# A change to a kernel

A Trainium2 kernel in raw Bass. Each change is traced through the code before it is run; then its result is given, and at the end why.

## The inputs

From the reference program:

~~~python
D_MODEL = 4096
BATCH = 1
SEQ = 512
DEPTH = 1
N_MEM = 256
D_MIX = D_MODEL
HEAD_DIM = 128
ATT_WIDTH = D_MIX // 2
ATT_HEADS = ATT_WIDTH // HEAD_DIM
ATT_KV_HEADS = 4
KV_WIDTH = ATT_KV_HEADS * HEAD_DIM
WINDOW = 128
BLOCK = 128
ROPE_THETA = 500000.0
ROT_DIM = HEAD_DIM // 4
LRU_WIDTH = D_MIX // 4
LRU_BLOCKS = 8
LRU_BLOCK_DIM = LRU_WIDTH // LRU_BLOCKS
CONV_WIDTH = 4
CONV_PAD = (2, 1)
LRU_C = 8.0
MEM_HEADS = 4
MEM_WIDTH = D_MIX // 4
MEM_HEAD_DIM = MEM_WIDTH // MEM_HEADS
EPS = 1e-6
SPLIT_WIDTHS = [ATT_WIDTH, KV_WIDTH, KV_WIDTH, LRU_WIDTH, MEM_WIDTH, ATT_WIDTH, LRU_WIDTH, MEM_WIDTH]
IN_WIDTH = sum(SPLIT_WIDTHS)
kernel_name = "hymba_bidir_swa_rglru_memxattn"
_drawn_inputs = setup_inputs
def setup_inputs(seed: int = 0) -> dict:
    key = jax.random.key(seed)
    ks = jax.random.split(key, 20)
    f32 = jnp.float32
    nrm = lambda k, shape, scale: jax.random.normal(k, shape, f32) * scale
    gain = lambda k, shape: 1.0 + 0.1 * jax.random.normal(k, shape, f32)
    u = jax.random.uniform(ks[11], (DEPTH, 2, LRU_WIDTH), f32, 0.9, 0.999)
    a0 = jnp.power(u, 1.0 / LRU_C)
    lam = jnp.log(a0) - jnp.log1p(-a0)
    return {
        "x": nrm(ks[0], (BATCH, SEQ, D_MODEL), 1.0),
        "mem": nrm(ks[1], (BATCH, N_MEM, D_MODEL), 1.0),
        "pre_norm_gain": gain(ks[2], (DEPTH, D_MODEL)),
        "w_in": nrm(ks[3], (DEPTH, D_MODEL, IN_WIDTH), D_MODEL ** -0.5),
        "att_sink": nrm(ks[4], (DEPTH, ATT_HEADS), 0.5),
        "conv_w": nrm(ks[5], (DEPTH, CONV_WIDTH, LRU_WIDTH), CONV_WIDTH ** -0.5),
        "conv_b": nrm(ks[6], (DEPTH, LRU_WIDTH), 0.02),
        "lru_w_a": nrm(ks[7], (DEPTH, 2, LRU_BLOCKS, LRU_BLOCK_DIM, LRU_BLOCK_DIM), LRU_BLOCK_DIM ** -0.5),
        "lru_b_a": nrm(ks[8], (DEPTH, 2, LRU_WIDTH), 0.02),
        "lru_w_x": nrm(ks[9], (DEPTH, 2, LRU_BLOCKS, LRU_BLOCK_DIM, LRU_BLOCK_DIM), LRU_BLOCK_DIM ** -0.5),
        "lru_b_x": nrm(ks[10], (DEPTH, 2, LRU_WIDTH), 0.02),
        "lru_lambda": lam,
        "mem_norm_gain": gain(ks[12], (DEPTH, D_MODEL)),
        "w_mem_kv": nrm(ks[13], (DEPTH, D_MODEL, 2 * MEM_WIDTH), D_MODEL ** -0.5),
        "att_out_gain": gain(ks[14], (DEPTH, ATT_WIDTH)),
        "lru_out_gain": gain(ks[15], (DEPTH, LRU_WIDTH)),
        "mem_out_gain": gain(ks[16], (DEPTH, MEM_WIDTH)),
        "w_out": nrm(ks[17], (DEPTH, D_MIX, D_MODEL), D_MIX ** -0.5),
        "post_norm_gain": gain(ks[18], (DEPTH, D_MODEL)),
    }
def setup_inputs(seed=0):
    import zlib
    import numpy as np
    out = dict(_drawn_inputs(seed))
    spreads = {}
    factors = {'att_sink': 8.0, 'lru_b_a': 38.373, 'lru_b_x': 23.35}
    for name, (base, spread) in spreads.items():
        noise = np.random.default_rng([zlib.crc32(name.encode()), seed]).standard_normal(out[name].shape)
        drawn = base * np.exp(spread * noise) if base else spread * noise
        out[name] = __import__('jax').numpy.asarray(drawn.astype(out[name].dtype))
    for name, factor in factors.items():
        out[name] = (out[name] * factor).astype(out[name].dtype)
    return out
~~~

## The kernel

This version passes the check below. Parts that the changes do not touch are left out, as marked.

~~~python
from contextlib import ExitStack, contextmanager
import numpy as np
import concourse.bass as bass
from concourse import mybir
F32 = mybir.dt.float32
F32R = mybir.dt.float32r
ALU = mybir.AluOpType
ACT = mybir.ActivationFunctionType
AX = mybir.AxisListType
P = 128
D_MODEL = 4096
SEQ = 512
N_MEM = 256
EPS = 1e-6
KT = D_MODEL // P
NT = 4
BW = NT * P
SB = SEQ // P
MB = N_MEM // P
# ... lines 20 to 24 left out
MEM_SCALE = float(MEM_D) ** -0.5
LRU_TILES = 8
LRU_C = 8.0
ROT = 32
MASKED = -1.0e30
FIRST = 1
B_XLRU, B_K, B_V, B_Q, B_QMEM, B_Z, B_OUT, B_END = 4, 6, 7, 8, 12, 14, 22, 30
# ... lines 32 to 35 left out
RING = 4
LEAD = 3
HEAD_AT = (1, 8, 15, 22)
TILE_AT = (0, 16)
MEMHEAD_AT = (1, 8, 15, 22)
# ... lines 41 to 47 stand in the diff
          g_att, g_lru, g_mem, w_out, post_g, rope_cos, rope_sin, band_mask, identity, out):
    ctx = ExitStack()
    with ctx:
        def sem(name):
            return ctx.enter_context(nc.semaphore(name))
        used = {}
        def at(offset, name, shape, dt=F32):
            used[name] = offset + 32 * ((int(np.prod(shape[1:])) + 7) // 8)
            return nc.alloc_sbuf_tensor_at(name, shape, dt, offset=offset)
# ... lines 57 to 64 left out
        HI = 32 * ((nc.sbuf_base + 31) // 32)
        LO = HI + KT * SEQ * 4
# ... lines 67 to 71 left out
        y_hi = at(HI, "y_hi", [P, KT, SEQ], F32R)
        y_lo = at(LO, "y_lo", [P, SB, D_MODEL], F32R)
        mem_rows = at(LO + 2 * D_MODEL * 4, "mem_rows", [P, MB, D_MODEL])
        x_fin = at(HI, "x_fin", [P, SB, D_MODEL])
        o_fin = at(LO, "o_fin", [P, SB, D_MODEL])
        top = nc.sbuf_usable_end
        W = Region(LO + KT * SEQ * 4, top)
        w_raw = W("w_raw", [P, RAW, BW])
        w_hi = W("w_hi", [P, RING, BW], F32R)
        w_lo = W("w_lo", [P, RING, BW], F32R)
# ... lines 82 to 88 stand in the diff
        cdec = W("cdec", [P, 2 * LRU_TILES])
        tiny = W("tiny", [P, 48])
        stage = W("stage", [P, NT, SEQ])
        sq_acc = W("sq_acc", [P, SEQ])
        sq_tmp = W("sq_tmp", [P, SEQ])
        at_side = W.now
        R = Region(at_side, top)
        par_rows = R("par_rows", [P, 2, P])
# ... lines 97 to 103 left out
        R.now = at_side + 20480
        m_rms = R("m_rms", [P, N_MEM])
        w_more = R("w_more", [P, MEM_RAW - RAW, BW])
        R = Region(at_side, top)
        r_bc = R("r_bc", [P, 3, SEQ])
        at_late = R.now
# ... lines 110 to 113 left out
        R = Region(at_mixer, top)
# ... lines 115 to 124 left out
        R = Region(at_mixer, top)
# ... lines 126 to 142 left out
        R = Region(at_late, top)
# ... lines 144 to 153 left out
        mp = R("mp", [P, SB, N_MEM])
        mpt_hi = R("mpt_hi", [P, MB, SEQ], F32R)
        mpt_lo = R("mpt_lo", [P, MB, SEQ], F32R)
        R = Region(at_late, top)
# ... lines 158 to 165 stand in the diff
            return nc.dram_tensor(name, shape, dt, kind="Internal").ap()
        kvT = scratch("kvT", [4 * BW, N_MEM])
        projT = scratch("projT", [10 * BW, SEQ])
        yT = scratch("yT", [D_MODEL, SEQ])
        gT_hi = scratch("gT_hi", [D_MODEL, SEQ])
        gT_lo = scratch("gT_lo", [D_MODEL, SEQ])
        o_rows = scratch("o_rows", [SEQ, D_MODEL])
        raw_in = [sem(f"raw_in{s}") for s in range(MEM_RAW)]
        hi_ready, lo_ready, unit_done = sem("hi_ready"), sem("lo_ready"), sem("unit_done")
        tile_done, act_evac, dve_evac = sem("tile_done"), sem("act_evac"), sem("dve_evac")
        sig_done, z_held = sem("sig_done"), sem("z_held")
        proj_stored, y_stored, g_stored = sem("proj_stored"), sem("y_stored"), sem("g_stored")
        ident_in, const_in, gain_in, par_in = (sem(n) for n in ("ident_in", "const_in", "gain_in", "par_in"))
        par_tr, par_ready = sem("par_tr"), sem("par_ready")
# ... lines 180 to 186 left out
        x_scl, x_trd, x_ev, u_split = (sem(n) for n in ("x_scl", "x_trd", "x_ev", "u_split"))
        swapped, rope_mul, rope_done = sem("swapped"), sem("rope_mul"), sem("rope_done")
        q_in, k_in, v_in = sem("q_in"), sem("k_in"), sem("v_in")
        q_hid, q_lod, k_hid, k_lod = (sem(n) for n in ("q_hid", "q_lod", "k_hid", "k_lod"))
        v_trd, v_hid, v_lod = sem("v_trd"), sem("v_hid"), sem("v_lod")
        scored, row_max, max_neg, sink_diff = (sem(n) for n in ("scored", "row_max", "max_neg", "sink_diff"))
        sink_set = sem("sink_set")
        exped, sink_exp, denom, recip, normed = (sem(n) for n in ("exped", "sink_exp", "denom", "recip", "normed"))
        p_trd, pt_hid, pt_lod, pv_done = (sem(n) for n in ("p_trd", "pt_hid", "pt_lod", "pv_done"))
        y_out, y_sq, y_acc, y_free = sem("y_out"), sem("y_sq"), sem("y_acc"), sem("y_free")
        l_zero, l_xin, l_win, conv = (sem(n) for n in ("l_zero", "l_xin", "l_win", "conv"))
        l_mm, l_sig, l_exp, l_asq, l_ix = (sem(n) for n in ("l_mm", "l_sig", "l_exp", "l_asq", "l_ix"))
        l_neg, l_mult, l_b, l_scan, l_sum = (sem(n) for n in ("l_neg", "l_mult", "l_b", "l_scan", "l_sum"))
# ... lines 200 to 202 left out
        m_scored, m_max, m_neg, m_exp, m_rec, m_norm = (
            sem(n) for n in ("m_scored", "m_max", "m_neg", "m_exp", "m_rec", "m_norm"))
        mp_trd, mp_hid, mp_lod, m_pv = (sem(n) for n in ("mp_trd", "mp_hid", "mp_lod", "m_pv"))
        r_sum, r_sqrt, r_ready = sem("r_sum"), sem("r_sqrt"), sem("r_ready")
# ... lines 207 to 214 stand in the diff
        block = ctx.enter_context(nc.Block())
        def f32(ap):
            return ap.bitcast(F32)
        def u_lo_tile(k):
# ... lines 219 to 224 stand in the diff
            if mem or (isinstance(B, int) and B < B_MEM_END):
                i = k % MEM_RAW
                return (w_raw[:, i, :] if i < RAW else w_more[:, i - RAW, :]), raw_in[i], \
                    16 * (KT // MEM_RAW * B + k // MEM_RAW + 1)
            before = B_MEM_END * KT // MEM_RAW
            return w_raw[:, k % RAW, :], raw_in[k % RAW], \
                16 * (KT // RAW * B + (before - B_MEM_END * KT // RAW + k // RAW + 1))
        def start_counts(eng, *sems):
            for s in sems:
                eng.sem_inc(s, FIRST)
        GATED = B_OUT - B_Z
        @block.sync
        def _(sp):
            half = D_MODEL // 2
            rows = lambda v: v.rearrange("a (t p) -> (a t) p", p=P)
            def mem_load(c):
                sp.dma_start(mem_rows[:, :, c * 512:(c + 1) * 512],
                             mem[0, :, c * 512:(c + 1) * 512].rearrange("(b p) n -> p b n", p=P)).then_inc(mem_in[c % 4], 16)
# ... lines 243 to 249 stand in the diff
                cols = slice(h * half, (h + 1) * half)
                sp.dma_start(x_rows[:, b, cols], x[0, b * P:(b + 1) * P, cols]).then_inc(xrow_in[b], 16)
            def weights(B, k, src, mem=False):
                place, loaded, _ = raw_slot(B, k, mem)
                if mem or (isinstance(B, int) and 32 * B + k < 32 * B_MEM_END + RAW):
                    if not (isinstance(B, int) and 32 * B + k < MEM_RAW):
                        sp.wait_ge(lo_ready, 32 * B + k - MEM_RAW + 1)
                else:
                    sp.wait_ge(lo_ready, 32 * B + k - RAW + 1)
                sp.dma_start(place, src).then_inc(loaded, 16)
            def w_block(B, mat, col, at_unit=None, mem=False):
                for k in range(KT):
                    if at_unit and mem:
                        at_unit(k)
                    weights(B, k, mat[0, k * P:(k + 1) * P, bass.ds(col * BW, BW)], mem)
                    if at_unit and not mem:
                        at_unit(k)
# ... lines 267 to 301 left out
                def go(k):
                    for i, s in enumerate(TILE_AT):
                        if k == s:
                            t = (B - B_LRU) * 2 + i
                            sp.wait_ge(l_zero, 2)
                            sp.wait_ge(proj_stored, 64 * B - 64)
                            sp.wait_ge(conv, FIRST + 4 * t)
                            sp.dma_start(l_in[:, 2:2 + SEQ], projT[bass.ds(t * P, P), :]).then_inc(l_xin, 16)
                            sp.wait_ge(l_mm, FIRST + 4 * t)
                            for which, w in enumerate((w_a, w_x)):
                                sp.dma_start(l_w[:, which, :, :],
                                             w[0, :, bass.ds(t, 1), :, :].rearrange("d t c e -> c (d t) e"))\
                                  .then_inc(l_win, 16)
# ... lines 315 to 320 left out
                def go(k):
                    g = B - B_ATT
                    if k == 0:
                        sp.wait_ge(proj_stored, 64 * B_Q)
                        sp.wait_ge(conv, FIRST + 4 * LRU_TILES)
                        sp.wait_ge(l_mm, FIRST + 4 * LRU_TILES)
                        sp.wait_ge(l_ix, FIRST + 2 * LRU_TILES)
                        sp.wait_ge(scored, FIRST + 16 * g)
                        sp.dma_start(k_raw[:, :], projT[bass.ds(g * P + 2 * BW, P), :]).then_inc(k_in, 16)
                    for i, s in enumerate(HEAD_AT):
                        if k == (1 if i == 0 else HEAD_AT[i - 1] + 9):
                            if i == 0:
                                sp.wait_ge(proj_stored, 64 * B - 64)
                            sp.wait_ge(scored, FIRST + 16 * g + 4 * i)
                            sp.dma_start(q_raw[:, :], projT[bass.ds(g * BW + (4 * BW + i * P), P), :])\
                              .then_inc(q_in, 16)
                    if k == 3:
                        sp.wait_ge(pv_done, FIRST + 4 * g)
                        sp.dma_start(v_raw[:, :], projT[bass.ds(g * P + 3 * BW, P), :]).then_inc(v_in, 16)
# ... lines 340 to 362 left out
            w_block(B_MEMATT, w_in, 10, mem_loads)
            def gate_loads(B):
                def go(k):
                    n = k - 9
                    if 0 <= n < NT:
                        if n == 0:
                            sp.wait_ge(y_stored, 16 * 32)
                        sp.wait_ge(g_mul, FIRST + 4 * (B - 15) + n)
                        if not (isinstance(B, int) and B == 15):
                            sp.wait_ge(g_norm, FIRST + 4 * (B - 15))
# ... lines 373 to 404 stand in the diff
                    sp.dma_start(out[0, c * P:(c + 1) * P, h * half:(h + 1) * half],
                                 o_fin[:, c, h * half:(h + 1) * half]).then_inc(stored, 16)
# ... lines 407 to 413 stand in the diff
                for n in range(NT):
                    if k == 0:
                        bank_free(n)
                    cols = slice(n * P, (n + 1) * P)
                    acc = G[n][:, 0:width]
                    pe.matmul(acc, w_hi[:, slot, cols], hi[:, k, :], start=(k == 0), stop=False)
                    pe.matmul(acc, w_hi[:, slot, cols], lo(k), start=False, stop=False)
                    mm = pe.matmul(acc, w_lo[:, slot, cols], hi[:, k, :], start=False, stop=(k == KT - 1))
                    if n == NT - 1:
                        mm.then_inc(unit_done, 1)
                    elif k == KT - 1:
                        mm.then_inc(tile_done, 1)
            def after_copy(B, gated=0):
                done = 2 * (B - gated) - 2
                def wait(n):
                    pe.wait_ge(dve_evac if n % 2 else act_evac, done + n // 2 + 1)
                return wait
            def after_gate(B):
                def wait(n):
                    pe.wait_ge(z_held, 4 * (B - 1 - B_Z) + n + 1)
                return wait
            def gemm(B, hi, lo, width=SEQ, bank_free=None, at_unit=None):
                for k in range(KT):
                    if at_unit:
# ... lines 438 to 445 stand in the diff
                if t % 4 == 0:
                    pe.wait_ge(mem_in[t // 4 % 4], 16 * (t // 16 + 1))
                if t >= 4:
                    pe.wait_ge(m_lod, t - 3)
                elif t == 2:
                    pe.wait_ge(par_ready, 1)
                for b in range(MB):
                    tr = pe.transpose(X[t % 4][:, b * P:(b + 1) * P], mem_rows[:, b, t * P:(t + 1) * P],
                                      ident[:, :])
                tr.then_inc(m_trd, 1)
# ... lines 456 to 458 left out
            def spread_rms(k):
                if k == 1:
# ... lines 461 to 463 left out
                    for b in range(MB):
                        mm = pe.matmul(X[0][:, b * P:(b + 1) * P], ones[:, :], m_diag[:, b, :], start=True, stop=True)
# ... lines 466 to 575 left out
            def mem_attention(k):
# ... lines 577 to 584 left out
                for h, s in enumerate(MEMHEAD_AT):
# ... lines 586 to 613 left out
                    if k == s + 7:
                        pe.wait_ge(m_norm, SB * h + SB)
                        pe.wait_ge(mv_lod, h + 1)
                        for b in range(MB):
                            for i in range(SB):
                                tr = pe.transpose(X[2 + b][:, i * P:(i + 1) * P], mp[:, i, b * P:(b + 1) * P],
                                                  ident[:, :])
                            tr.then_inc(mp_trd, 1)
            def mem_values(h):
                pe.wait_ge(mp_lod, 2 * h + 2)
                pe.wait_ge(m_exp, SB * h + SB)
                for t in range(2):
                    for b in range(MB):
# ... lines 627 to 629 left out
                        mm = pe.matmul(X[t][:, :], mv_lo[:, v], mpt_hi[:, b, :], start=False, stop=(b == MB - 1))
                    mm.then_inc(m_pv, 1)
            gemm(B_MEMATT, u_hi, u_lo_tile, at_unit=mem_attention)
            def mem_norm(k):
                if k == 2:
                    pe.wait_ge(y_acc, FIRST + 32)
                    pe.wait_ge(y_sq, FIRST + 32)
                    out_norm(2, r_bc[:, 2, :], 2)
            gemm(B_Z + 1, u_hi, u_lo_tile, bank_free=after_gate(B_Z + 1), at_unit=mem_norm)
            with pe.Fori(B_Z + 2, B_OUT) as B:
                gemm(B, u_hi, u_lo_tile, bank_free=after_gate(B))
# ... lines 641 to 672 stand in the diff
                if not (isinstance(B, int) and 32 * B + k < RING):
                    act.wait_ge(unit_done, 32 * B + k - RING + 1)
                act.copy(w_hi[:, k % RING, :], raw).then_inc(hi_ready, 1)
            def u_part(k):
                act.wait_ge(x_ev, FIRST + k + 1)
                act.copy(u_hi[:, k, :].rearrange("p (b n) -> p b n", b=SB), x_rows[:, :, k * P:(k + 1) * P])\
                   .then_inc(u_split, 1)
            def evac(B, width=SEQ):
                for n in (0, 2):
                    act.wait_ge(tile_done, 3 * B + n + 1)
                    act.copy(stage[:, n, 0:width], G[n][:, 0:width]).then_inc(act_evac, 1)
            def body(B, side=None, before=None, evacuate=evac):
                for j in range(LEAD, KT + LEAD):
                    b, k = (B, j) if j < KT else (B + 1, j - KT)
                    if before:
                        before(j)
                    if not (isinstance(B, int) and B == B_END - 1 and j >= KT):
                        split(b, k)
                    if side:
                        side(j - LEAD)
                evacuate(B)
            def proj_evac(B, width=SEQ):
                act.wait_ge(proj_stored, 64 * B)
                evac(B, width)
            def m_part(t):
                act.wait_ge(m_trd, t + 1)
# ... lines 699 to 705 stand in the diff
                split(0, k)
            def x_square(q):
                b, c = q // 4, q % 4
                act.wait_ge(xrow_in[b], 32)
                if q:
                    act.wait_ge(x_sq, q)
                act.activation(x_sqs[:, :], x_rows[:, b, c * 1024:(c + 1) * 1024], ACT.Square,
                               accum_out=x_ss[:, b, c:c + 1]).then_inc(x_sq, 1)
            def first_side(t):
                if t == 30:
                    act.wait_ge(m_stat, 20)
                    act.activation(m_rstd[:, :], m_mv[:, :, 1], ACT.Sqrt).then_inc(m_sqrt, 1)
# ... lines 718 to 733 left out
                def go(t):
                    if t % 2 == 1:
                        kt = 16 * (B - 2) + t // 2
                        act.wait_ge(x_trd, FIRST + kt + 1)
                        act.activation(x_rows[:, :, kt * P:(kt + 1) * P],
                                       X[(t // 2) % 4][:, :].rearrange("p (b n) -> p b n", b=SB), ACT.Copy,
                                       scale=gains[:, G_PRE + kt:G_PRE + kt + 1]).then_inc(x_ev, 1)
# ... lines 741 to 750 left out
            with act.Fori(B_LRU, B_ATT) as B:
                def lru(t):
                    for i, s in enumerate(TILE_AT):
                        T = 2 * (B - B_LRU) + i
# ... lines 755 to 841 left out
            def mem_attention(t):
# ... lines 843 to 854 left out
                for h, s in enumerate(MEMHEAD_AT):
# ... lines 856 to 867 left out
                    if t == s + 5:
                        for i in range(SB):
                            act.wait_ge(m_neg, 2 * h + i // 2 + 1)
                            act.wait_ge(mp_trd, 2 * h)
                            act.activation(mp[:, i, :], X[i // 2][:, (i % 2) * N_MEM:(i % 2 + 1) * N_MEM], ACT.Exp,
                                           bias=mrow[:, 4 + i:5 + i], scale=MEM_SCALE,
                                           accum_out=mrow[:, 8 + i:9 + i]).then_inc(m_exp, 1)
# ... lines 875 to 880 left out
            def gates(B, late=None):
                def go(t):
                    if late:
                        late(t)
                    if t >= 6 and t % 2 == 0 and t < 6 + 2 * NT:
                        n = (t - 6) // 2
                        at_g = 4 * (B - 1 - B_Z) + n
                        act.wait_ge(g_mul, FIRST + at_g + 1)
                        if n >= 2:
                            act.wait_ge(g_stored, 128 * (B - 1 - B_Z) + 32 * (n - 1))
                        else:
                            act.wait_ge(g_stored, 128 * (B - 1 - B_Z))
                        act.copy(g_hi[:, n % 2, :], g_y[:, n, :]).then_inc(g_hid, 1)
                return go
# ... lines 895 to 930 stand in the diff
                dve.tensor_tensor(w_lo[:, k % RING, :], raw_slot(B, k)[0], f32(w_hi[:, k % RING, :]),
                                  ALU.subtract).then_inc(lo_ready, 1)
            def u_part(k):
                dve.wait_ge(u_split, k + 1)
                dve.tensor_tensor(u_lo_tile(k), x_rows[:, :, k * P:(k + 1) * P],
                                  f32(u_hi[:, k, :]).rearrange("p (b n) -> p b n", b=SB), ALU.subtract)
            def evac(B, width=SEQ):
                for n in (1, 3):
                    if n == 1:
                        dve.wait_ge(tile_done, 3 * B + n + 1)
                    else:
                        dve.wait_ge(unit_done, 32 * B + 32)
                    dve.tensor_copy(stage[:, n, 0:width], G[n][:, 0:width]).then_inc(dve_evac, 1)
            def body(B, side=None, before=None, evacuate=evac):
                for j in range(LEAD, KT + LEAD):
                    b, k = (B, j) if j < KT else (B + 1, j - KT)
                    if before:
                        before(j)
                    if not (isinstance(B, int) and B == B_END - 1 and j >= KT):
                        split(b, k)
                    if side:
                        side(j - LEAD)
                evacuate(B)
# ... lines 954 to 1045 left out
            def lru(B, rope=None):
                def go(t):
                    if rope is not None:
                        rope_swap(B, rope, t)
                    for i, s in enumerate(TILE_AT):
                        T = 2 * (B - B_LRU) + i
# ... lines 1052 to 1199 left out
            def gates(B, which, late=None):
                def go(t):
                    if late:
                        late(t)
                    if t >= 5 and t < 5 + 2 * NT:
                        n = (t - 5) // 2
                        at_g = 4 * (B - 1 - B_Z) + n
                        if t % 2 == 1:
                            dve.wait_ge(gy_in[n], 16 * (B - B_Z))
                            dve.wait_ge(r_ready, which + 1)
                            dve.scalar_tensor_tensor(g_y[:, n, :], g_y[:, n, :],
                                                     gains[:, bass.ds(at_g + G_OUT, 1)] if not isinstance(B, int)
                                                     else gains[:, at_g + G_OUT:at_g + G_OUT + 1],
                                                     r_bc[:, which, :], ALU.mult, ALU.mult).then_inc(g_norm, 1)
                            dve.wait_ge(g_norm, FIRST + at_g + 1)
                            dve.wait_ge(z_held, at_g + 1)
                            dve.tensor_tensor(g_y[:, n, :], g_y[:, n, :], stage[:, n, :], ALU.mult)\
                               .then_inc(g_mul, 1)
                        else:
                            dve.wait_ge(g_hid, at_g + 1)
                            dve.tensor_tensor(g_lo[:, n % 2, :], g_y[:, n, :], f32(g_hi[:, n % 2, :]),
                                              ALU.subtract).then_inc(g_lod, 1)
                return go
            body(B_Z + 1, gates(B_Z + 1, 0, lambda t: rms(2) if t == 2 else None), evacuate=hold)
            with dve.Fori(B_Z + 2, B_Z + 5) as B:
                body(B, gates(B, 0), evacuate=hold)
# ... lines 1226 to 1287 stand in the diff
            def store(B, dst, width=SEQ, rope=None):
                if not (isinstance(B, int) and B == 0):
                    pool.wait_ge(proj_stored, 64 * B)
                for n in range(NT):
                    copied(B, n)
                    if width == N_MEM:
                        v = stage[:, n, 0:width]
                        pool.tensor_tensor(v, v, m_rms[:, :], ALU.mult).then_inc(kv_scaled, 1)
# ... lines 1296 to 1374 left out
            for i in range(8):
                pool.wait_ge(y_out, 16 + i + 1)
                pool.dma_start(yT[(24 + i) * P:(25 + i) * P, :], stage[:, 2, :]).then_inc(y_stored, 16)
                pool.wait_ge(y_sq, FIRST + 24 + i + 1)
                pool.wait_ge(y_acc, FIRST + 24 + i)
                pool.tensor_tensor(r_bc[:, 2, :], r_bc[:, 2, :], sq_tmp[:, :], ALU.add).then_inc(y_acc, 1)
            with pool.Fori(0, 8) as z:
                for n in range(NT):
                    for part, made, dst in ((g_hi, g_hid, gT_hi), (g_lo, g_lod, gT_lo)):
                        pool.wait_ge(made, (FIRST if made is g_lod else 0) + 4 * z + n + 1)
                        pool.sem_inc(passed, 1)
# ... lines 1386 to 1411 stand in the diff
def shape_constants():
    half = ROT // 2
    inv_freq = np.power(np.float32(500000.0), -np.arange(half, dtype=np.float32) * np.float32(2.0) / np.float32(ROT))
    ang = np.arange(SEQ, dtype=np.float32)[None, :] * inv_freq[:, None]
# ... lines 1416 to 1436 left out
~~~

## The check

Each version is built for the chip and then run in the instruction-level simulator with its race detector on. The run must end, and the outputs must be finite and agree with the reference within bounds. A version can fail by a data race, a semaphore race, a deadlock, NaN or inf, wrong values, a read of memory that it has not written, or a refusal by the build. The simulator fills memory that was never written with NaN and refuses most reads of bytes that still belong to an earlier tile. The race detector takes semaphore waits and drains, with what follows from them, as order. Queue order serves between TensorE's matmuls and transposes, except in the row-tile case below; on another engine it does not order a compute instruction's write after an earlier compute instruction's read, whatever the distance. It also counts as data races, when nothing orders them, two engines on one PSUM bank and 32-partition quadrant, reads included; two matmuls from different row tiles of one tiling mode into one bank and quadrant; and two Pool instructions in which different Q7 cores both read or both write the same 16 partitions, the cores being counted from each operand's start partition. A wait on an engine's compute instruction covers its earlier compute instructions. Most reads of SBUF or PSUM bytes last written under another tensor's name are refused, padding included.

## Change 1, to the kernel above

~~~diff
--- before.py
+++ after.py
@@ -41,7 +41,7 @@
 BAND = [(max(i - 1, 0), min(i + 1, SB - 1) - max(i - 1, 0) + 1) for i in range(SB)]
 PT_FIRST = (0, 1, 4, 7)
 PT_AT = (0, 2, 5, 8)
-G_MEM, G_PRE, G_OUT, G_POST = 0, 32, 64, 96
+G_MEM, G_PRE, G_OUT, N_GAINS = 0, 32, 64, 96
 PAR = 88
 C_CONVW, C_CONVB, C_BA, C_BX, C_LAM = 0, 32, 40, 56, 72
 def hymba(nc, x, mem, pre_g, w_in, sink, conv_w, conv_b, w_a, b_a, w_x, b_x, lam, mem_g, w_mem,
@@ -82,7 +82,7 @@
         ident = W("ident", [P, P])
         ones = W("ones", [P, P])
         mask = W("mask", [P, 3 * P])
-        gains = W("gains", [P, P])
+        gains = W("gains", [P, N_GAINS])
         par = W("par", [P, PAR])
         sinks = W("sinks", [P, HEADS])
         eps = W("eps", [P, 1])
@@ -158,8 +158,10 @@
         g_y = R("g_y", [P, NT, SEQ])
         g_hi = R("g_hi", [P, 2, SEQ], F32R)
         g_lo = R("g_lo", [P, 2, SEQ], F32R)
-        og = R("og", [P, 2, SEQ])
-        o_nat = R("o_nat", [P, SB, BW])
+        o_buf = R("o_buf", [P, 2, SB, BW])
+        post_row = R("post_row", [P, BW])
+        o_ss = R("o_ss", [P, SB, 8])
+        x_end = at(at_late, "x_end", [P, D_MODEL // 2])
         G = [ctx.enter_context(nc.psum_tensor(f"gemm{n}", [P, SEQ], F32)) for n in range(NT)]
         X = [ctx.enter_context(nc.psum_tensor(f"side{n}", [P, SEQ], F32)) for n in range(4)]
         def scratch(name, shape, dt=F32):
@@ -207,8 +209,8 @@
         gy_in = [sem(f"gy_in{n}") for n in range(NT)]
         g_norm, g_mul, g_hid, g_lod = (sem(n) for n in ("g_norm", "g_mul", "g_hid", "g_lod"))
         y_in = [sem(f"y_in{i}") for i in range(4)]
-        acc_zero, o_gain, o_sq, o_acc, o_trd = (sem(n) for n in ("acc_zero", "o_gain", "o_sq", "o_acc", "o_trd"))
-        on_act, on_dve, o_stored, o_free = sem("on_act"), sem("on_dve"), sem("o_stored"), sem("o_free")
+        acc_zero, post_in, o_sq, o_out = (sem(n) for n in ("acc_zero", "post_in", "o_sq", "o_out"))
+        o_stored, o_free = sem("o_stored"), sem("o_free")
         passed = sem("passed")
         fin_in, last_in = sem("fin_in"), sem("last_in")
         f_sum, f_sqrt, f_rs, f_done, stored = (sem(n) for n in ("f_sum", "f_sqrt", "f_rs", "f_done", "stored"))
@@ -219,6 +221,8 @@
             return u_lo[:, :, k * P:(k + 1) * P]
         def y_lo_tile(k):
             return y_lo[:, :, k * P:(k + 1) * P]
+        def column(tile, i):
+            return tile[:, i:i + 1] if isinstance(i, int) else tile[:, bass.ds(i, 1)]
         def m_lo_tile(k):
             return m_lo[:, k, :]
         def raw_slot(B, k, mem=False):
@@ -243,7 +247,7 @@
             mem_load(0)
             sp.dma_start(ident[:, :], identity).then_inc(ident_in, 16)
             for at_row, v in ((G_MEM, mem_g), (G_PRE, pre_g), (G_OUT, g_att), (G_OUT + 16, g_lru),
-                              (G_OUT + 24, g_mem), (G_POST, post_g)):
+                              (G_OUT + 24, g_mem)):
                 n = v.shape[1] // P
                 sp.dma_start(par_rows[at_row:at_row + n, 0, :], rows(v)).then_inc(gain_in, 16)
             def x_load(b, h):
@@ -373,32 +377,53 @@
                         sp.wait_ge(g_lod, FIRST + 4 * (B - 15))
                         sp.dma_start(g_y[:, n, :], yT[bass.ds((B - 15) * BW + n * P, P), :]).then_inc(gy_in[n], 16)
                 return go
-            with sp.Fori(B_Z + 1, B_OUT) as B:
+            with sp.Fori(B_Z + 1, B_OUT - 1) as B:
                 w_block(B, w_in, B - 4, gate_loads(B))
-            def y_loads(k):
+            def y_load(t):
+                sp.wait_ge(unit_done, 32 * (B_OUT - 1) + t + 1)
+                sp.wait_ge(g_stored, 128 * (t // NT + 1))
+                sp.dma_start(f32(y_hi[:, t, :]), gT_hi[t * P:(t + 1) * P, :]).then_inc(y_in[t // 8], 16)
+                sp.dma_start(f32(y_lo_tile(t)), gT_lo[t * P:(t + 1) * P, :].rearrange("p (b n) -> p b n", b=SB))\
+                  .then_inc(y_in[t // 8], 16)
+            def first_y_loads(k):
+                gate_loads(B_OUT - 1)(k)
+                if k >= 9:
+                    y_load(k - 9)
+            w_block(B_OUT - 1, w_in, B_OUT - 5, first_y_loads)
+            def post_load(B, k):
+                if k == 16:
+                    if not (isinstance(B, int) and B == B_OUT):
+                        sp.wait_ge(o_out, 4 * (B - B_OUT))
+                    sp.dma_start(post_row[:, :], post_g[0:1, bass.ds((B - B_OUT) * BW, BW)].partition_broadcast(P))\
+                      .then_inc(post_in, 16)
+            def last_y_loads(k):
                 gate_loads(B_OUT)(k)
-                tiles = (2 * k, 2 * k + 1) if k < 14 else (28, 29, 30, 31) if k == 22 else ()
-                for t in tiles:
-                    sp.wait_ge(unit_done, 32 * (B_OUT - 1) + t + 1)
-                    sp.wait_ge(g_stored, (128 * 7 if t < 28 else 128 * 8))
-                    sp.dma_start(f32(y_hi[:, t, :]), gT_hi[t * P:(t + 1) * P, :]).then_inc(y_in[t // 8], 16)
-                    sp.dma_start(f32(y_lo_tile(t)), gT_lo[t * P:(t + 1) * P, :].rearrange("p (b n) -> p b n", b=SB))\
-                      .then_inc(y_in[t // 8], 16)
-            w_block(B_OUT, w_out, 0, y_loads)
+                if k < 5:
+                    y_load(23 + k)
+                if k == 22:
+                    for t in range(28, KT):
+                        y_load(t)
+                post_load(B_OUT, k)
+            w_block(B_OUT, w_out, 0, last_y_loads)
             with sp.Fori(B_OUT + 1, B_END - 1) as B:
-                w_block(B, w_out, B - B_OUT)
-            def fin_load(c):
-                sp.wait_ge(unit_done, 32 * (B_END - 1) + 8 * c + 8)
+                w_block(B, w_out, B - B_OUT, lambda k: post_load(B, k))
+            def fin_load(j, loaded):
+                sp.wait_ge(unit_done, 32 * (B_END - 1) + 4 * j + 4)
                 sp.wait_ge(o_stored, 16 * 7)
-                sp.dma_start(x_fin[:, c, :], x[0, c * P:(c + 1) * P, :]).then_inc(last_in if c == 3 else fin_in, 16)
-                end = min((c + 1) * 1024, 7 * BW)
-                sp.dma_start(o_fin[:, :, c * 1024:end],
-                             o_rows[:, c * 1024:end].rearrange("(b p) n -> p b n", p=P)).then_inc(last_in if c == 3 else fin_in, 16)
+                c, cols = j // 2, slice((j % 2) * half, (j % 2 + 1) * half)
+                sp.dma_start(x_fin[:, c, cols], x[0, c * P:(c + 1) * P, cols]).then_inc(loaded, 16)
+                sp.dma_start(o_fin[:, :, j * BW:(j + 1) * BW],
+                             o_rows[:, j * BW:(j + 1) * BW].rearrange("(b p) n -> p b n", p=P)).then_inc(loaded, 16)
             def last_loads(k):
-                if k in (13, 21, 29):
-                    fin_load((k - 13) // 8)
+                post_load(B_END - 1, k)
+                if k == 4:
+                    sp.wait_ge(g_stored, 128 * 8)
+                    sp.dma_start(x_end[:, :], x[0, 3 * P:4 * P, half:2 * half]).then_inc(fin_in, 16)
+                if k >= 12 and k % 4 == 0:
+                    fin_load((k - 12) // 4, fin_in)
             w_block(B_END - 1, w_out, 7, last_loads)
-            fin_load(3)
+            fin_load(5, fin_in)
+            fin_load(6, last_in)
             for h in range(2):
                 for c in range(SB):
                     sp.wait_ge(f_done, SB * h + c + 1)
@@ -407,7 +432,7 @@
             sp.wait_ge(stored, 16 * 2 * SB)
         @block.tensor
         def _(pe):
-            start_counts(pe, l_mm, o_trd, p_trd, pv_done, scored, v_trd, x_trd)
+            start_counts(pe, l_mm, p_trd, pv_done, scored, v_trd, x_trd)
             def unit(B, k, hi, lo, width, bank_free):
                 pe.wait_ge(lo_ready, 32 * B + k + 1)
                 slot = k % RING
@@ -438,8 +463,8 @@
                         at_unit(k)
                     unit(B, k, hi, lo, width, bank_free or after_copy(B))
             pe.wait_ge(ident_in, 16)
-            pe.wait_ge(gain_in, 16 * 6)
-            pe.transpose(X[2][:, 0:P], par_rows[:, 0, :], ident[:, :]).then_inc(par_tr, 1)
+            pe.wait_ge(gain_in, 16 * 5)
+            pe.transpose(X[2][:, 0:N_GAINS], par_rows[0:N_GAINS, 0, :], ident[0:N_GAINS, 0:N_GAINS]).then_inc(par_tr, 1)
             def mem_transpose(t):
                 if t >= KT:
                     return
@@ -641,32 +666,34 @@
             def y_ready(k):
                 if k % 8 == 0:
                     pe.wait_ge(y_in[k // 8], 256)
-            gemm(B_OUT, y_hi, y_lo_tile, bank_free=after_gate(B_OUT), at_unit=y_ready)
-            def out_rows(B, n):
-                pe.wait_ge(o_gain, 4 * (B - 1 - B_OUT) + n + 1)
-                pe.wait_ge(on_act, FIRST + 2 * (B - 1 - B_OUT))
-                pe.wait_ge(on_dve, FIRST + 2 * (B - 1 - B_OUT))
-                for b in range(SB):
-                    tr = pe.transpose(X[n][:, b * P:(b + 1) * P], og[:, n % 2, b * P:(b + 1) * P], ident[:, :])
-                tr.then_inc(o_trd, 1)
-            def out_side(B):
-                def go(k):
-                    if 2 <= k < 2 + 2 * NT and k % 2 == 0:
-                        out_rows(B, (k - 2) // 2)
-                return go
-            with pe.Fori(B_OUT + 1, B_END - 1) as B:
-                gemm(B, y_hi, y_lo_tile, bank_free=after_copy(B, GATED), at_unit=out_side(B))
-            gemm(B_END - 1, y_hi, y_lo_tile, bank_free=after_copy(B_END - 1, GATED), at_unit=out_side(B_END - 1))
-            pe.wait_ge(o_acc, FIRST + 32)
-            for b in range(SB):
-                mm = pe.matmul(G[0][:, b:b + 1], sq_acc[:, b * P:(b + 1) * P], ones[:, 0:1], start=(b == 0),
-                               stop=(b == SB - 1), skip_group_check=True)
-            mm.then_inc(f_sum, 1)
-            for n in range(NT):
-                out_rows(B_END, n)
+            def out_gemm(B, bank_free, at_unit=None):
+                for k in range(KT):
+                    if at_unit:
+                        at_unit(k)
+                    pe.wait_ge(lo_ready, 32 * B + k + 1)
+                    slot = k % RING
+                    for n in range(SB):
+                        if k == 0:
+                            bank_free(n)
+                        hi, lo = y_hi[:, k, n * P:(n + 1) * P], y_lo[:, n, k * P:(k + 1) * P]
+                        acc = G[n][:, :]
+                        pe.matmul(acc, hi, w_hi[:, slot, :], start=(k == 0), stop=False)
+                        pe.matmul(acc, hi, w_lo[:, slot, :], start=False, stop=False)
+                        mm = pe.matmul(acc, lo, w_hi[:, slot, :], start=False, stop=(k == KT - 1))
+                        if n == SB - 1:
+                            mm.then_inc(unit_done, 1)
+                        elif k == KT - 1:
+                            mm.then_inc(tile_done, 1)
+            def after_out(B):
+                def wait(n):
+                    pe.wait_ge(o_sq, 4 * (B - 1 - B_OUT) + n + 1)
+                return wait
+            out_gemm(B_OUT, after_gate(B_OUT), y_ready)
+            with pe.Fori(B_OUT + 1, B_END) as B:
+                out_gemm(B, after_out(B))
         @block.scalar
         def _(act):
-            start_counts(act, l_sig, on_act, x_ev, y_sq)
+            start_counts(act, l_sig, x_ev, y_sq)
             def split(B, k):
                 raw, loaded, count = raw_slot(B, k)
                 act.wait_ge(loaded, count)
@@ -699,7 +726,7 @@
                 act.activation(m_hi[:, t, :], X[t % 4][:, 0:N_MEM], ACT.Copy,
                                scale=gains[:, G_MEM + t:G_MEM + t + 1]).then_inc(m_hid, 1)
             act.wait_ge(par_tr, 1)
-            act.copy(gains[:, :], X[2][:, 0:P]).then_inc(par_ready, 1)
+            act.copy(gains[:, :], X[2][:, 0:N_GAINS]).then_inc(par_ready, 1)
             act.wait_ge(par_ready, 1)
             for k in range(LEAD):
                 m_part(k)
@@ -895,36 +922,25 @@
             body(B_Z + 1, gates(B_Z + 1, lambda t: rms(2, 2, 1024.0) if t == 2 else None), evacuate=sigmoids)
             with act.Fori(B_Z + 2, B_OUT) as B:
                 body(B, gates(B), evacuate=sigmoids)
-            def out_evac(B):
-                act.wait_ge(g_mul, FIRST + 32)
-                act.wait_ge(o_gain, 4 * (B - B_OUT))
-                act.wait_ge(o_sq, 4 * (B - B_OUT))
-                evac(B)
-            body(B_OUT, gates(B_OUT), evacuate=out_evac)
-            def row_tiles(B, last=False):
-                def go(t):
-                    for n in (0, 2):
-                        if t == 2 + 2 * n:
-                            act.wait_ge(o_trd, FIRST + 4 * (B - 1 - B_OUT) + n + 1)
-                            if last:
-                                o = o_fin[:, :, 7 * BW + n * P:7 * BW + (n + 1) * P]
-                            else:
-                                act.wait_ge(o_free, FIRST + B - 1 - B_OUT)
-                                o = o_nat[:, :, n * P:(n + 1) * P]
-                            act.copy(o, X[n][:, :].rearrange("p (b n) -> p b n", n=P)).then_inc(on_act, 1)
-                return go
+            def out_squares(B):
+                o = B - B_OUT
+                for n in range(SB):
+                    act.wait_ge(o_out, 4 * o + n + 1)
+                    act.wait_ge(g_mul, FIRST + 32)
+                    if not (isinstance(B, int) and B == B_OUT):
+                        act.wait_ge(o_sq, 4 * o)
+                    act.activation(stage[:, n, :], G[n][:, :], ACT.Square,
+                                   accum_out=column(o_ss[:, n, :], o)).then_inc(o_sq, 1)
+            body(B_OUT, gates(B_OUT), evacuate=out_squares)
             with act.Fori(B_OUT + 1, B_END - 1) as B:
-                body(B, row_tiles(B), evacuate=out_evac)
-            body(B_END - 1, row_tiles(B_END - 1), evacuate=out_evac)
+                body(B, evacuate=out_squares)
+            body(B_END - 1, evacuate=out_squares)
             act.wait_ge(f_sum, 1)
-            act.activation(tiny[:, 0:SB], G[0][:, 0:SB], ACT.Sqrt, bias=eps[:, :],
+            act.activation(tiny[:, 0:SB], tiny[:, 0:SB], ACT.Sqrt, bias=eps[:, :],
                            scale=1.0 / D_MODEL).then_inc(f_sqrt, 1)
-            act.wait_ge(unit_done, 32 * B_END)
-            for t in (2, 6):
-                row_tiles(B_END, last=True)(t)
         @block.vector
         def _(dve):
-            start_counts(dve, conv, g_lod, g_mul, g_norm, k_lod, l_neg, l_scan, on_dve, pt_lod,
+            start_counts(dve, conv, g_lod, g_mul, g_norm, k_lod, l_neg, l_scan, pt_lod,
                          q_lod, row_max)
             def split(B, k):
                 dve.wait_ge(hi_ready, 32 * B + k + 1)
@@ -1226,62 +1242,45 @@
             with dve.Fori(B_Z + 5, B_Z + 7) as B:
                 body(B, gates(B, 1), evacuate=hold)
             body(B_OUT - 1, gates(B_OUT - 1, 2), evacuate=hold)
-            def out_evac(B):
-                dve.wait_ge(o_gain, 4 * (B - B_OUT))
-                dve.wait_ge(o_sq, 4 * (B - B_OUT))
-                evac(B)
-            body(B_OUT, gates(B_OUT, 2), evacuate=out_evac)
-            def out_gain(B, n):
-                at_o = 4 * (B - 1 - B_OUT) + n
-                if n % 2:
-                    dve.wait_ge(dve_evac, 2 * (B - 1 - GATED) + n // 2 + 1)
-                else:
-                    dve.wait_ge(act_evac, 2 * (B - 1 - GATED) + n // 2 + 1)
-                dve.wait_ge(o_trd, FIRST + 4 * (B - 1 - B_OUT) + max(n - 1, 0))
-                dve.tensor_scalar(og[:, n % 2, :], stage[:, n, :], gains[:, bass.ds(at_o + G_POST, 1)]
-                                  if not isinstance(B, int) else gains[:, at_o + G_POST:at_o + G_POST + 1],
-                                  None, ALU.mult).then_inc(o_gain, 1)
-            def row_tile(B, n, last=False):
-                dve.wait_ge(o_trd, FIRST + 4 * (B - 1 - B_OUT) + n + 1)
-                if last:
-                    o = o_fin[:, :, 7 * BW + n * P:7 * BW + (n + 1) * P]
-                else:
-                    dve.wait_ge(o_free, FIRST + B - 1 - B_OUT)
-                    o = o_nat[:, :, n * P:(n + 1) * P]
-                dve.tensor_copy(o, X[n][:, :].rearrange("p (b n) -> p b n", n=P)).then_inc(on_dve, 1)
-            def out_side(B):
-                def go(t):
-                    for n in range(NT):
-                        if t == 1 + 2 * n:
-                            out_gain(B, n)
-                        if t == 2 + 2 * n and n % 2:
-                            row_tile(B, n)
+            def out_rows(B, buffer=None):
+                def go(_):
+                    o = B - B_OUT
+                    for n in range(SB):
+                        if n < SB - 1:
+                            dve.wait_ge(tile_done, 3 * B + n + 1)
+                        else:
+                            dve.wait_ge(unit_done, 32 * B + 32)
+                        if n == 0:
+                            dve.wait_ge(post_in, 16 * o + 16)
+                            if buffer is not None and not (isinstance(B, int) and B == B_OUT):
+                                dve.wait_ge(o_free, o)
+                        dst = o_fin[:, n, 7 * BW:8 * BW] if buffer is None else o_buf[:, buffer, n, :]
+                        dve.tensor_tensor(dst, G[n][:, :], post_row[:, :], ALU.mult).then_inc(o_out, 1)
                 return go
-            with dve.Fori(B_OUT + 1, B_END - 1) as B:
-                body(B, out_side(B), evacuate=out_evac)
-            body(B_END - 1, out_side(B_END - 1), evacuate=out_evac)
-            for n in range(NT):
-                out_gain(B_END, n)
-                if n == 2:
-                    row_tile(B_END, 1, last=True)
-            row_tile(B_END, 3, last=True)
+            body(B_OUT, gates(B_OUT, 2), evacuate=out_rows(B_OUT, 0))
+            with dve.Fori(0, 3) as pair:
+                body(2 * pair + (B_OUT + 1), evacuate=out_rows(2 * pair + (B_OUT + 1), 1))
+                body(2 * pair + (B_OUT + 2), evacuate=out_rows(2 * pair + (B_OUT + 2), 0))
+            body(B_END - 1, evacuate=out_rows(B_END - 1))
+            dve.wait_ge(o_sq, 32)
+            dve.reduce_sum(tiny[:, 0:SB], o_ss[:, :, :], AX.X).then_inc(f_sum, 1)
             dve.wait_ge(f_sqrt, 1)
             dve.reciprocal(tiny[:, 16:16 + SB], tiny[:, 0:SB]).then_inc(f_rs, 1)
             dve.wait_ge(f_rs, 1)
             half = D_MODEL // 2
-            dve.wait_ge(on_act, FIRST + 16)
-            dve.wait_ge(on_dve, FIRST + 16)
-            dve.wait_ge(fin_in, 16 * 2 * 3)
+            dve.wait_ge(o_out, 32)
+            dve.wait_ge(fin_in, 16 * 13)
             for h in range(2):
                 for c in range(SB):
                     if h == 0 and c == 3:
                         dve.wait_ge(last_in, 32)
                     cols = slice(h * half, (h + 1) * half)
+                    x_part = x_end[:, :] if h == 1 and c == 3 else x_fin[:, c, cols]
                     dve.scalar_tensor_tensor(o_fin[:, c, cols], o_fin[:, c, cols], tiny[:, 16 + c:17 + c],
-                                             x_fin[:, c, cols], ALU.mult, ALU.add).then_inc(f_done, 1)
+                                             x_part, ALU.mult, ALU.add).then_inc(f_done, 1)
         @block.gpsimd
         def _(pool):
-            start_counts(pool, l_b, l_ix, o_acc, y_acc, y_free, o_free, rope_done)
+            start_counts(pool, l_b, l_ix, y_acc, y_free, o_free, rope_done)
             pool.memset(sq_acc[:, :], 0.0).then_inc(acc_zero, 1)
             def copied(B, n):
                 pool.wait_ge(dve_evac if n % 2 else act_evac, 2 * B + n // 2 + 1)
@@ -1386,26 +1385,17 @@
                         pool.dma_start(dst[bass.ds(z * BW + n * P, P), :], f32(part[:, n % 2, :]))\
                             .then_inc(g_stored, 16)
                     pool.wait_ge(g_stored, 128 * z + 32 * n + 32)
-            pool.wait_ge(r_sum, 1)
-            pool.memset(sq_acc[:, :], 0.0).then_inc(acc_zero, 1)
-            pool.wait_ge(acc_zero, 2)
-            def squares(o, n):
-                pool.wait_ge(dve_evac if n % 2 else act_evac, 2 * (o + B_Z) + n // 2 + 1)
-                pool.wait_ge(o_acc, FIRST + 4 * o + n)
-                pool.tensor_tensor(sq_tmp[:, :], stage[:, n, :], stage[:, n, :], ALU.mult).then_inc(o_sq, 1)
-                pool.wait_ge(o_sq, 4 * o + n + 1)
-                pool.tensor_tensor(sq_acc[:, :], sq_acc[:, :], sq_tmp[:, :], ALU.add).then_inc(o_acc, 1)
-            with pool.Fori(0, 7) as o:
-                for n in range(NT):
-                    squares(o, n)
-                pool.wait_ge(on_act, FIRST + 2 * o + 2)
-                pool.wait_ge(on_dve, FIRST + 2 * o + 2)
-                pool.dma_start(o_rows[:, bass.ds(o * BW, BW)].rearrange("(b p) n -> p b n", p=P), o_nat[:, :, :])\
-                    .then_inc(o_stored, 16)
+            def out_store(o, buffer):
+                pool.wait_ge(o_out, 4 * o + 4)
+                pool.sem_inc(passed, 1)
+                pool.dma_start(o_rows[:, bass.ds(o * BW, BW)].rearrange("(b p) n -> p b n", p=P),
+                               o_buf[:, buffer, :, :]).then_inc(o_stored, 16)
                 pool.wait_ge(o_stored, 16 * o + 16)
                 pool.sem_inc(o_free, 1)
-            for n in range(NT):
-                squares(7, n)
+            with pool.Fori(0, 3) as pair:
+                out_store(2 * pair, 0)
+                out_store(2 * pair + 1, 1)
+            out_store(6, 0)
 _INS = ["x", "mem", "pre_norm_gain", "w_in", "att_sink", "conv_w", "conv_b", "lru_w_a", "lru_b_a", "lru_w_x",
         "lru_b_x", "lru_lambda", "mem_norm_gain", "w_mem_kv", "att_out_gain", "lru_out_gain", "mem_out_gain",
         "w_out", "post_norm_gain"]
~~~

### Trace

1. Hunks in order.
- `G_POST` goes, `N_GAINS` = 96; `gains` is [P, 96].
- `og`, `o_nat` give way to `o_buf` [P,2,4,512], `post_row`, `o_ss` [P,4,8]; `x_end` lies at `at_late`.
- Semaphores `post_in`, `o_out` are new; `column` is new.
- SP: five gain loads; y loads start in block 21; `post_load`; `fin_load(j)` for j 0..6; `x_end` load.
- PE: 96-row transpose into X[2]; `out_gemm` into G[0..3]; `after_out`.
- ACT: `out_squares` reads G[n], writes `stage`, `o_ss`; Sqrt in place on `tiny`.
- DVE: `out_rows` reads G[n], writes `o_buf` or `o_fin`; `reduce_sum`; `fin_in` 208.
- Pool: `out_store` alternates two buffers; `o_free` keeps its start count.

2. Gains. Rows loaded: 0-31, 32-63, 64-79, 80-87, 88-95, five DMAs, so 80 = `16 * 5`. The transpose reads exactly rows 0:96 and yields [128, 96]. The highest gain column read is `at_g + G_OUT` = 31 + 64 = 95, in range.

3. Early y loads. `y_hi` and `y_lo` tile t presumably overlay the u tiles; those definitions are left out. `y_load(t)` waits `unit_done` >= 672 + t + 1, the end of unit (21, t), the last reader. Can SP block PE? In block 21 the load for t = k − 9 is issued after weights k, so unit t already has its weights. `g_stored` >= 128·(t//4+1): t = 22 needs 768, groups z 0..5, gated in blocks 15..20. t = 24..27 need 896, group 6, gated during block 21 from loads SP issued at k 9..12. t = 28..31 at k = 22 need 1024, as in the old code. Pool waits for each pair of stores before the next, so the totals are exact. Each `y_in` gets 16 DMAs = 256, matching `y_ready`.

4. PSUM banks in `out_gemm`. Each output is [128, 512] fp32, one bank, `start` at k = 0 only. `unit_done` gets 32 and `tile_done` 3 per block, as before. DVE reads G[n] after `tile_done` 3B+n+1 or `unit_done` 32B+32. ACT reads G[n] after `o_out` >= 4o+n+1, so never beside DVE on that bank. PE rewrites G[n] after `o_sq` >= 4(o−1)+n+1, which follows both readers. For B = 23, n = 0: `o_sq` >= 1. `o_sq` has no start count and only ACT raises it now. Closed.

5. `out_squares` writes. `stage[:, n, :]` was read by the gate multiply: `act.wait_ge(g_mul, FIRST + 32)` closes that. The rewrite in the next block follows `o_sq` >= 4o. `o_ss` columns o = 0..7 for n = 0..3 are all written before `dve.wait_ge(o_sq, 32)`. The Trainium skill, ScalarE: Activation LUTs, lists the accumulator output; the destination here is a loop-indexed column, as the old gain scalar was an indexed operand. Tokens sit on partitions, so `tiny[:, c]` matches `o_fin[:, c]`.

6. `post_row`. Load o waits `o_out` >= 4o, the end of all reads of block o−1. DVE waits `post_in` >= 16o+16. Load o+1 needs `o_out` 4o+4, which follows that wait, so one DMA is in flight per wait. At k = 16 of block B, `o_out` of block B−1 comes after DVE's split (B, 2) only. No cycle.

7. `o_buf` reuse. `o_free` starts at 1 and reads 2+s after store s. DVE at o waits `o_free` >= o. o = 1: buffer 1, first use. o = 2: >= 2, store 0 done, buffer 0 free. o = 6: >= 6, store 4 done, buffer 0. Correct. Pool's buffers 0,1,0,1,0,1,0 match DVE's: B = 23+2·pair gives 1, B = 24+2·pair gives 0. `o_stored` waits are serial.

8. `x_fin` over `y_hi`. A y_hi tile is 2048 B; half a row of `x_fin` is 8192 B, tiles 4j..4j+3. The wait `unit_done` >= 928 + 4j + 4 covers them. j = 6 ends at tile 27. `o_fin[:, :, j*512:(j+1)*512]` overlays y_lo tiles 4j..4j+3, same wait. `x_end` covers `g_y` slots 0..3 exactly (8192 B); `g_stored` >= 1024 follows the g_hi and g_lo writes that read `g_y`, through Pool's `made` waits. Pool's g_lod wait for the last store covers DVE's earlier reads.

9. Last block on DVE. `dst = o_fin[:, n, 7 * BW:8 * BW]`, columns 3584..4095 of row block n, bytes of `y_lo[:, n, 3584:4096]`, that is k = 28..31 for the same n. PE reads `y_lo[:, n, k*P:(k+1)*P]` for bank n only. Is n = 0 written while PE still reads it? `tile_done` 3B+1 fires on the last matmul of (k = 31, n = 0), which is the one reading `lo`; earlier matmuls are covered. Later matmuls read n' > 0, other bytes. Closed by `dve.wait_ge(tile_done, 3 * B + n + 1)`.

10. Final counts. `fin_in`: `x_end` 1 DMA, k = 12,16,20,24,28 give j 0..4, plus j = 5: 1 + 12 = 13 DMAs = 208. `last_in` = 32 from j = 6, which loads `x_fin[:, 3, 0:half]` and `o_fin[:, :, 3072:3584]`. h = 0, c = 0..2 read columns 0..2047 (j 0..3) and x_fin from j = 0, 2, 4. The wait at (0, 3) precedes every h = 1 step, which needs j = 6. `o_out` >= 32 covers the last block. At k = 28, j = 4 needs unit 19 done, with weights to 28 issued; `o_stored` 112 needs block 28 evacuated, after split (29, 2). No cycle.

11. `tiny[:, 0:4]`. The reduce writes it after `o_sq` 32; earlier users of `tiny` are in left-out lines, and the old Sqrt wrote these same bytes at the same stage. Sqrt follows `f_sum`, the reciprocal `f_sqrt`, the final ops `f_rs`. Removed `acc_zero` wait 2 had only removed users.

12. Remaining overlays. `o_buf`, `post_row`, `o_ss` lie at `at_late` + 16384 onward, over mixer tiles whose last use is by block 14. The first `post_row` load has no wait of its own; SP has passed `g_stored` and `y_stored` 512 waits, downstream of the mixer outputs. Region size goes from 16384 + 12288 = 28672 B to 16384 + 16384 + 2048 + 128 = 34944 B, minus 128 B from `gains`. The total cannot be formed; the mixer regions at the same base are left out.

13. Repeated `gate_loads(B_OUT - 1)` is now static with B = 21; its `g_norm` wait is still taken since B ≠ 15. The Fori covers 15..20, columns B − 4, and block 21 uses column 17 = `B_OUT - 5`. Consistent.

14. Weighing. No fault was found in the printed lines. The riskiest new access is DVE's write of `o_fin[:, n, 7*BW:8*BW]` over `y_lo` while PE still runs, closed by the `tile_done` and `unit_done` waits. Residual doubt lies in the 6 KiB growth, the loop-indexed `accum_out` and the 96-row transpose. The version is expected to pass.

Verdict before the run: it passes the check (chance of passing: 72 in 100).

### Result

The version passed the check.

## Why change 1 passed

A near version failed with a data race:

~~~text
PsumBankConflict: PSUM bank conflict (core 0): DVE READ(gemm0) and the earlier Activation READ(gemm0) both use PSUM bank 0, partitions 0-31, and nothing orders them: the earlier instruction is Activation instruction #1312 and engine DVE is only synchronized with Activation instructions through #1311.
Prior Instruction I-11926 : ACT Activation wait:S[g_mul]>=33 out=[dt.float32@stage_71_set:[[2048, 128], [1, 512]], dt.float32@o_ss_130_set:[[32, 128], [1, 1]]] in=[dt.float32@gemm0_set:[[512, 128], [1, 512]], 0, 1, 0] func=ActivationFunctionType.Square  update:S[o_sq]++1
[cut]
~~~

From that version to this one:

~~~diff
--- before.py
+++ after.py
@@ -687,5 +687,4 @@
             def after_out(B):
                 def wait(n):
-                    pe.wait_ge(o_out, 4 * (B - 1 - B_OUT) + n + 1)
                     pe.wait_ge(o_sq, 4 * (B - 1 - B_OUT) + n + 1)
                 return wait
@@ -927,8 +926,5 @@
                 o = B - B_OUT
                 for n in range(SB):
-                    if n < SB - 1:
-                        act.wait_ge(tile_done, 3 * B + n + 1)
-                    else:
-                        act.wait_ge(unit_done, 32 * B + 32)
+                    act.wait_ge(o_out, 4 * o + n + 1)
                     act.wait_ge(g_mul, FIRST + 32)
                     if not (isinstance(B, int) and B == B_OUT):
~~~

The change gives each output bank `G[n]` two readers: DVE's `tensor_tensor(dst, G[n][:, :], post_row[:, :], ALU.mult)` and ACT's `Square` into `stage` and `o_ss`. The deciding rule is in the check's statement, and the Trainium skill, PSUM — Partial Sum Buffer, gives it for the chip: two engines on one bank and quadrant at once collide, read against read included.

In the near version ACT waited on `tile_done` 3B+n+1 or `unit_done` 32B+32, the same counts DVE waits on, so these waits ordered neither reader against the other. The message names that pair: a DVE read of `gemm0` and the ACT `Square` that updates `o_sq`, on bank 0, partitions 0-31, with DVE synchronized only through ACT instruction #1311 while the read is #1312.

This version puts `act.wait_ge(o_out, 4 * o + n + 1)` there. DVE raises `o_out` once per bank, so ACT reads `G[n]` after DVE has finished it, and after the matmuls through DVE's own wait. `pe.wait_ge(o_sq, 4 * (B - 1 - B_OUT) + n + 1)` then follows both readers, which is why PE's `o_out` wait could go. Before the change `evac` gave each bank of an output block one reader, ACT on 0 and 2, DVE on 1 and 3. On the chip: not run.

The trace in hindsight. Step 4 decided it: it placed ACT's read of `G[n]` behind `o_out` >= 4o+n+1, the very ordering the near version lacked, and PE's rewrite behind `o_sq`, which the near version also had. The pass settles, for the build and the simulator, the three doubts of step 14: the growth from 28672 B to 34944 B fits, the loop-indexed `accum_out` is accepted, and so is the 96-row transpose. Step 3 presumed the overlay of `y_hi` and `y_lo` on the u tiles; steps 11 and 12 rested on left-out users of `tiny` and left-out mixer regions; step 5 accepted the indexed accumulator output by analogy with an indexed scalar operand.

To carry over. When a change makes both ScalarE and VectorE read the same PSUM bank, check that one waits on the other's completion semaphore; a shared wait on the matmul orders neither against the other. TensorE's rewrite of the bank may then wait on the later reader alone.
